# Expert row work of the first token block: one shared row counter for the u and v halves, and new pacing across the u phase and the final accumulation loop

A Trainium2 kernel in Tile, reviewed for correctness before it was run.

## The reference

~~~python
import jax, jax.numpy as jnp
from jax import lax
import numpy as np
D_MODEL = 1024
BATCH = 1
SEQ = 512
DEPTH = 1
CHUNK = 64
HEAD_DIM = 64
N_HEADS_SB = 4
N_HEADS_CH = 8
CONV_CH = 256
CONV_WIDTH = 3
N_PREV_CHUNKS = 8
BAND = (N_PREV_CHUNKS + 1) * CHUNK
REL_CLIP = 128
Q_BLOCK = 128
D_SB = N_HEADS_SB * HEAD_DIM
D_CH = N_HEADS_CH * HEAD_DIM
D_MIX = D_SB + D_CH + CONV_CH
D_IN = 3 * D_SB + 3 * D_CH + 3 * CONV_CH
N_OUT_GROUPS = D_MIX // HEAD_DIM
D_FF = ((8 * D_MODEL // 3 + 255) // 256) * 256
EPS = 1e-6
def rmsnorm(x, w):
    xf = x.astype(jnp.float32)
    y = xf * lax.rsqrt(jnp.mean(xf * xf, axis=-1, keepdims=True) + EPS)
    return (y * w.astype(jnp.float32)).astype(x.dtype)
def group_rmsnorm(y, w):
    b, s, _ = y.shape
    yg = y.astype(jnp.float32).reshape(b, s, N_OUT_GROUPS, HEAD_DIM)
    yg = yg * lax.rsqrt(jnp.mean(yg * yg, axis=-1, keepdims=True) + EPS)
    return (yg.reshape(b, s, D_MIX) * w.astype(jnp.float32)).astype(y.dtype)
def to_heads(t):
    b, s, _ = t.shape
    return t.reshape(b, s, -1, HEAD_DIM).transpose(0, 2, 1, 3)
def from_heads(t):
    b, h, s, d = t.shape
    return t.transpose(0, 2, 1, 3).reshape(b, s, h * d)
def stick_breaking_attention(q, k, v):
    b, h, s, d = q.shape
    n = s // Q_BLOCK
    qb = (q.astype(jnp.float32) * (d ** -0.5)).reshape(b, h, n, Q_BLOCK, d)
    kb = k.astype(jnp.float32).reshape(b, h, n, Q_BLOCK, d)
    vb = v.astype(jnp.float32).reshape(b, h, n, Q_BLOCK, d)
    idx = jnp.arange(Q_BLOCK)
    after_mat = (idx[:, None] > idx[None, :]).astype(jnp.float32)
    diag_mask = idx[None, :] < idx[:, None]
    out = jnp.zeros((b, h, n, Q_BLOCK, d), jnp.float32)
    carry = jnp.zeros((b, h, n, Q_BLOCK), jnp.float32)
    for o in range(n):
        z = jnp.einsum('bhnqd,bhnkd->bhnqk', qb[:, :, o:], kb[:, :, :n - o])
        log_rest = jax.nn.log_sigmoid(-z)
        if o == 0:
            log_rest = jnp.where(diag_mask, log_rest, 0.0)
        after = jnp.einsum('bhnqj,js->bhnqs', log_rest, after_mat) + carry[:, :, o:, :, None]
        w = jnp.exp(jax.nn.log_sigmoid(z) + after)
        if o == 0:
            w = jnp.where(diag_mask, w, 0.0)
        out = out.at[:, :, o:].add(jnp.einsum('bhnqk,bhnkd->bhnqd', w, vb[:, :, :n - o]))
        carry = carry.at[:, :, o:].add(jnp.sum(log_rest, axis=-1))
    return out.reshape(b, h, s, d).astype(v.dtype)
def chunked_relpos_attention(q, k, v, rel_bias):
    b, h, s, d = q.shape
    nc = s // CHUNK
    pad = N_PREV_CHUNKS * CHUNK
    qc = (q.astype(jnp.float32) * (d ** -0.5)).reshape(b, h, nc, CHUNK, d)
    kpad = jnp.pad(k, ((0, 0), (0, 0), (pad, 0), (0, 0))).reshape(b, h, nc + N_PREV_CHUNKS, CHUNK, d)
    vpad = jnp.pad(v, ((0, 0), (0, 0), (pad, 0), (0, 0))).reshape(b, h, nc + N_PREV_CHUNKS, CHUNK, d)
    band_idx = jnp.arange(nc)[:, None] + jnp.arange(N_PREV_CHUNKS + 1)[None, :]
    kb = kpad[:, :, band_idx].reshape(b, h, nc, BAND, d).astype(jnp.float32)
    vb = vpad[:, :, band_idx].reshape(b, h, nc, BAND, d).astype(jnp.float32)
    scores = jnp.einsum('bhcqd,bhckd->bhcqk', qc, kb)
    p = jnp.arange(CHUNK)[:, None]
    m = jnp.arange(BAND)[None, :]
    rel = jnp.clip(N_PREV_CHUNKS * CHUNK + p - m, -REL_CLIP, REL_CLIP) + REL_CLIP
    bias = rel_bias.astype(jnp.float32)[:, rel]
    valid = jnp.repeat(band_idx >= N_PREV_CHUNKS, CHUNK, axis=1)
    scores = jnp.where(valid[None, None, :, None, :], scores + bias[None, :, None], -jnp.inf)
    probs = jax.nn.softmax(scores, axis=-1)
    out = jnp.einsum('bhcqk,bhckd->bhcqd', probs, vb)
    return out.reshape(b, h, s, d).astype(v.dtype)
def short_conv_mixer(gate_b, gate_c, xc, conv_w):
    hc = gate_c * xc
    y = lax.conv_general_dilated(
        hc, conv_w[:, None, :].astype(hc.dtype), window_strides=(1,),
        padding=[(CONV_WIDTH - 1, 0)], dimension_numbers=('NWC', 'WIO', 'NWC'),
        feature_group_count=CONV_CH)
    return gate_b * y
def swiglu(x, w_gate, w_up, w_down):
    return (jax.nn.silu(x @ w_gate) * (x @ w_up)) @ w_down
def first_inputs(seed: int = 0) -> dict:
    key = jax.random.key(seed)
    ks = jax.random.split(key, 14)
    f32 = jnp.float32
    def gain(k, n):
        return 1.0 + 0.02 * jax.random.normal(k, (DEPTH, n), f32)
    return {
        "x": jax.random.normal(ks[0], (BATCH, SEQ, D_MODEL), f32),
        "attn_norm_w": gain(ks[1], D_MODEL),
        "w_in": jax.random.normal(ks[2], (DEPTH, D_MODEL, D_IN), f32) * D_MODEL ** -0.5,
        "q_norm_w": gain(ks[3], HEAD_DIM),
        "k_norm_w": gain(ks[4], HEAD_DIM),
        "rel_bias": 0.1 * jax.random.normal(ks[5], (DEPTH, N_HEADS_CH, 2 * REL_CLIP + 1), f32),
        "conv_w": jax.random.normal(ks[6], (DEPTH, CONV_WIDTH, CONV_CH), f32) * CONV_WIDTH ** -0.5,
        "out_norm_w": gain(ks[7], D_MIX),
        "w_out": jax.random.normal(ks[8], (DEPTH, D_MIX, D_MODEL), f32) * D_MIX ** -0.5,
        "ffn_norm_w": gain(ks[9], D_MODEL),
        "w_gate": jax.random.normal(ks[10], (DEPTH, D_MODEL, D_FF), f32) * D_MODEL ** -0.5,
        "w_up": jax.random.normal(ks[11], (DEPTH, D_MODEL, D_FF), f32) * D_MODEL ** -0.5,
        "w_down": jax.random.normal(ks[12], (DEPTH, D_FF, D_MODEL), f32) * D_FF ** -0.5,
    }
def first_block(x, attn_norm_w, w_in, q_norm_w, k_norm_w, rel_bias, conv_w, out_norm_w,
              w_out, ffn_norm_w, w_gate, w_up, w_down):
    widths = [D_SB] * 3 + [D_CH] * 3 + [CONV_CH] * 3
    split_points = [int(v) for v in np.cumsum(widths)[:-1]]
    for l in range(DEPTH):
        h = rmsnorm(x, attn_norm_w[l])
        proj = h @ w_in[l]
        (q_a, k_a, v_a, q_b, k_b, v_b, g_b, g_c, x_c) = jnp.split(proj, split_points, axis=-1)
        y_sb = from_heads(stick_breaking_attention(to_heads(q_a), to_heads(k_a), to_heads(v_a)))
        qh = rmsnorm(to_heads(q_b), q_norm_w[l])
        kh = rmsnorm(to_heads(k_b), k_norm_w[l])
        y_ch = from_heads(chunked_relpos_attention(qh, kh, to_heads(v_b), rel_bias[l]))
        y_cv = short_conv_mixer(g_b, g_c, x_c, conv_w[l])
        y = group_rmsnorm(jnp.concatenate([y_sb, y_ch, y_cv], axis=-1), out_norm_w[l])
        x = x + y @ w_out[l]
        x = x + swiglu(rmsnorm(x, ffn_norm_w[l]), w_gate[l], w_up[l], w_down[l])
    return x
CONV_CH_2 = D_MODEL
CONV_WIDTH_2 = 31
N_Q_HEADS = 16
N_KV_HEADS = 2
GROUP = N_Q_HEADS // N_KV_HEADS
ATTN_W = N_Q_HEADS * HEAD_DIM
KV_W = N_KV_HEADS * HEAD_DIM
WINDOW = 128
BLOCK = 128
ROPE_THETA = 10000.0
PEER_HEADS = 8
N_KEYS = 128
N_EXPERTS = N_KEYS * N_KEYS
PEER_DKEY = 256
PEER_DHALF = PEER_DKEY // 2
PEER_TOPK = 16
PEER_CHUNK = 128
IN_COLS = 2 * CONV_CH_2 + ATTN_W + 2 * KV_W + 2 * D_MODEL
NEG = -1e30
def rmsnorm_2(x, g):
    xf = x.astype(jnp.float32)
    y = xf * lax.rsqrt(jnp.mean(xf * xf, axis=-1, keepdims=True) + EPS)
    return (y * g.astype(jnp.float32)).astype(x.dtype)
def layernorm(x, g, b):
    xf = x.astype(jnp.float32)
    mu = jnp.mean(xf, axis=-1, keepdims=True)
    xc = xf - mu
    y = xc * lax.rsqrt(jnp.mean(xc * xc, axis=-1, keepdims=True) + EPS)
    return (y * g.astype(jnp.float32) + b.astype(jnp.float32)).astype(x.dtype)
def rope(t, positions):
    half = HEAD_DIM // 2
    inv = ROPE_THETA ** (-(jnp.arange(half, dtype=jnp.float32) * 2.0 / HEAD_DIM))
    ang = positions.astype(jnp.float32)[..., None] * inv
    cos = jnp.cos(ang)[:, :, None, :]
    sin = jnp.sin(ang)[:, :, None, :]
    tf = t.astype(jnp.float32)
    t1, t2 = tf[..., :half], tf[..., half:]
    out = jnp.concatenate([t1 * cos - t2 * sin, t2 * cos + t1 * sin], axis=-1)
    return out.astype(t.dtype)
def conformer_conv(val, gate, conv_w, conv_b, ln_g, ln_b, w_conv_out):
    u = val * jax.nn.sigmoid(gate)
    up = jnp.pad(u, ((0, 0), (CONV_WIDTH_2 - 1, 0), (0, 0)))
    y = lax.conv_general_dilated(
        up, conv_w[:, None, :], window_strides=(1,), padding="VALID",
        dimension_numbers=("NWC", "WIO", "NWC"), feature_group_count=CONV_CH_2) + conv_b
    y = jax.nn.silu(layernorm(y, ln_g, ln_b))
    return y @ w_conv_out
def swa_sink_attention(q, k, v, sinks):
    B, S = q.shape[0], q.shape[1]
    nb = S // BLOCK
    qb = q.reshape(B, nb, BLOCK, N_KV_HEADS, GROUP, HEAD_DIM)
    def band(t):
        tp = jnp.pad(t, ((0, 0), (BLOCK, 0), (0, 0), (0, 0)))
        tb = tp.reshape(B, nb + 1, BLOCK, N_KV_HEADS, HEAD_DIM)
        return jnp.concatenate([tb[:, :-1], tb[:, 1:]], axis=2)
    kb, vb = band(k), band(v)
    s = jnp.einsum("bnqhgd,bnkhd->bnhgqk", qb, kb,
                   preferred_element_type=jnp.float32) * (HEAD_DIM ** -0.5)
    qi = jnp.arange(BLOCK)[:, None]
    kj = jnp.arange(2 * BLOCK)[None, :]
    rel = qi + BLOCK - kj
    in_window = (rel >= 0) & (rel < WINDOW)
    not_pad = (kj >= BLOCK)[None] | (jnp.arange(nb)[:, None, None] > 0)
    mask = in_window[None] & not_pad
    s = jnp.where(mask[None, :, None, None], s, NEG)
    sk = sinks.astype(jnp.float32).reshape(N_KV_HEADS, GROUP)[:, :, None, None]
    m = jnp.maximum(jnp.max(s, axis=-1, keepdims=True), sk)
    e = jnp.exp(s - m)
    p = e / (jnp.sum(e, axis=-1, keepdims=True) + jnp.exp(sk - m))
    o = jnp.einsum("bnhgqk,bnkhd->bnqhgd", p.astype(v.dtype), vb)
    return o.reshape(B, S, ATTN_W)
def peer(h, w_pq, sub_keys, u_emb, v_emb):
    B, S, D = h.shape
    q = (h @ w_pq).reshape(B, S, PEER_HEADS, 2, PEER_DHALF)
    sc = jnp.einsum("bshcd,hcnd->bshcn", q, sub_keys,
                    preferred_element_type=jnp.float32)
    s_top, i_top = lax.top_k(sc, PEER_TOPK)
    cand = s_top[..., 0, :, None] + s_top[..., 1, None, :]
    cand_idx = i_top[..., 0, :, None] * N_KEYS + i_top[..., 1, None, :]
    cand = cand.reshape(B, S, PEER_HEADS, PEER_TOPK * PEER_TOPK)
    cand_idx = cand_idx.reshape(B, S, PEER_HEADS, PEER_TOPK * PEER_TOPK)
    best, pos = lax.top_k(cand, PEER_TOPK)
    expert_idx = jnp.take_along_axis(cand_idx, pos, axis=-1)
    gate = jax.nn.softmax(best, axis=-1).astype(h.dtype)
    n_chunks = (B * S) // PEER_CHUNK
    hc = h.reshape(n_chunks, PEER_CHUNK, D)
    ic = expert_idx.reshape(n_chunks, PEER_CHUNK, PEER_HEADS * PEER_TOPK)
    gc = gate.reshape(n_chunks, PEER_CHUNK, PEER_HEADS * PEER_TOPK)
    def chunk(args):
        hx, idx, g = args
        a = jax.nn.gelu(jnp.einsum("ced,cd->ce", u_emb[idx], hx), approximate=False)
        return jnp.einsum("ce,ced->cd", g * a, v_emb[idx])
    out = lax.map(chunk, (hc, ic, gc))
    return out.reshape(B, S, D)
def second_inputs(seed: int = 0) -> dict:
    key = jax.random.key(seed)
    ks = jax.random.split(key, 20)
    f32 = jnp.float32
    nrm = lambda k, shape, scale: jax.random.normal(k, shape, f32) * scale
    L = DEPTH
    return {
        "x": nrm(ks[0], (BATCH, SEQ, D_MODEL), 1.0),
        "positions": jnp.broadcast_to(jnp.arange(SEQ, dtype=jnp.int32)[None, :], (BATCH, SEQ)),
        "norm1_g": 1.0 + nrm(ks[1], (L, D_MODEL), 0.02),
        "w_in": nrm(ks[2], (L, D_MODEL, IN_COLS), D_MODEL ** -0.5),
        "b_in": nrm(ks[3], (L, IN_COLS), 0.01),
        "conv_w": nrm(ks[4], (L, CONV_WIDTH_2, CONV_CH_2), CONV_WIDTH_2 ** -0.5),
        "conv_b": nrm(ks[5], (L, CONV_CH_2), 0.01),
        "conv_ln_g": 1.0 + nrm(ks[6], (L, CONV_CH_2), 0.02),
        "conv_ln_b": nrm(ks[7], (L, CONV_CH_2), 0.01),
        "w_conv_out": nrm(ks[8], (L, CONV_CH_2, D_MODEL), CONV_CH_2 ** -0.5),
        "attn_sinks": nrm(ks[9], (L, N_Q_HEADS), 0.5),
        "w_attn_o": nrm(ks[10], (L, ATTN_W, D_MODEL), ATTN_W ** -0.5),
        "w_out": nrm(ks[11], (L, D_MODEL, D_MODEL), D_MODEL ** -0.5),
        "norm2_g": 1.0 + nrm(ks[12], (L, D_MODEL), 0.02),
        "w_peer_q": nrm(ks[13], (L, D_MODEL, PEER_HEADS * PEER_DKEY), D_MODEL ** -0.5),
        "peer_sub_keys": nrm(ks[14], (L, PEER_HEADS, 2, N_KEYS, PEER_DHALF), PEER_DHALF ** -0.5),
        "peer_u": nrm(ks[15], (L, N_EXPERTS, D_MODEL), D_MODEL ** -0.5),
        "peer_v": nrm(ks[16], (L, N_EXPERTS, D_MODEL), (PEER_HEADS * PEER_TOPK) ** -0.5),
        "final_g": 1.0 + nrm(ks[17], (D_MODEL,), 0.02),
    }
def second_block(x, positions, norm1_g, w_in, b_in, conv_w, conv_b, conv_ln_g, conv_ln_b,
              w_conv_out, attn_sinks, w_attn_o, w_out, norm2_g, w_peer_q, peer_sub_keys,
              peer_u, peer_v, final_g):
    B, S, _ = x.shape
    c0 = CONV_CH_2
    c1 = c0 + CONV_CH_2
    c2 = c1 + ATTN_W
    c3 = c2 + KV_W
    c4 = c3 + KV_W
    c5 = c4 + D_MODEL
    for l in range(DEPTH):
        h = rmsnorm_2(x, norm1_g[l])
        z = h @ w_in[l] + b_in[l]
        glu_val, glu_gate, q, k, v, g_conv, g_attn = jnp.split(z, [c0, c1, c2, c3, c4, c5], axis=-1)
        conv_out = conformer_conv(glu_val, glu_gate, conv_w[l], conv_b[l],
                                  conv_ln_g[l], conv_ln_b[l], w_conv_out[l])
        q = rope(q.reshape(B, S, N_Q_HEADS, HEAD_DIM), positions)
        k = rope(k.reshape(B, S, N_KV_HEADS, HEAD_DIM), positions)
        v = v.reshape(B, S, N_KV_HEADS, HEAD_DIM)
        attn_out = swa_sink_attention(q, k, v, attn_sinks[l]) @ w_attn_o[l]
        merged = jax.nn.sigmoid(g_conv) * conv_out + jax.nn.sigmoid(g_attn) * attn_out
        x = x + merged @ w_out[l]
        h2 = rmsnorm_2(x, norm2_g[l])
        x = x + peer(h2, w_peer_q[l], peer_sub_keys[l], peer_u[l], peer_v[l])
    return rmsnorm_2(x, final_g)
def setup_inputs(seed=0):
    out = dict(first_inputs(seed))
    for name, value in second_inputs(seed + 1).items():
        if name != "x":
            out[name + "_2"] = value
    return out
def reference(
    x, attn_norm_w, w_in, q_norm_w, k_norm_w, rel_bias, conv_w, out_norm_w, w_out, ffn_norm_w,
    w_gate, w_up, w_down, positions_2, norm1_g_2, w_in_2, b_in_2, conv_w_2, conv_b_2,
    conv_ln_g_2, conv_ln_b_2, w_conv_out_2, attn_sinks_2, w_attn_o_2, w_out_2, norm2_g_2,
    w_peer_q_2, peer_sub_keys_2, peer_u_2, peer_v_2, final_g_2,
):
    x = first_block(
        x, attn_norm_w, w_in, q_norm_w, k_norm_w, rel_bias, conv_w, out_norm_w, w_out,
        ffn_norm_w, w_gate, w_up, w_down,
    )
    return second_block(
        x, positions_2, norm1_g_2, w_in_2, b_in_2, conv_w_2, conv_b_2, conv_ln_g_2, conv_ln_b_2,
        w_conv_out_2, attn_sinks_2, w_attn_o_2, w_out_2, norm2_g_2, w_peer_q_2, peer_sub_keys_2,
        peer_u_2, peer_v_2, final_g_2,
    )
_drawn_inputs = setup_inputs
def setup_inputs(seed=0):
    import zlib
    import numpy as np
    out = dict(_drawn_inputs(seed))
    spreads = {}
    factors = {'q_norm_w': 4.404,
     'k_norm_w': 5.506,
     'out_norm_w': 3.567,
     'ffn_norm_w': 4.873,
     'norm1_g_2': 8.0,
     'b_in_2': 8.0,
     'conv_b_2': 64.0,
     'conv_ln_g_2': 64.0,
     'conv_ln_b_2': 64.0,
     'attn_sinks_2': 200.0,
     'norm2_g_2': 64.0,
     'final_g_2': 23.037}
    for name, (base, spread) in spreads.items():
        noise = np.random.default_rng([zlib.crc32(name.encode()), seed]).standard_normal(out[name].shape)
        drawn = base * np.exp(spread * noise) if base else spread * noise
        out[name] = __import__('jax').numpy.asarray(drawn.astype(out[name].dtype))
    for name, factor in factors.items():
        out[name] = (out[name] * factor).astype(out[name].dtype)
    return out
~~~

## The kernel before

This version passed the check below.

Parts that the change does not touch are left out, as marked.

~~~python
import math
from itertools import chain
from contextlib import ExitStack
import numpy as np
import concourse.bass as bass
import concourse.tile as tile
from concourse import mybir
F32 = mybir.dt.float32
F32R = mybir.dt.float32r
BF16 = mybir.dt.bfloat16
I32 = mybir.dt.int32
U32 = mybir.dt.uint32
AF = mybir.ActivationFunctionType
ALU = mybir.AluOpType
AX = mybir.AxisListType
PSUM = bass.MemoryType.PSUM
DRAM = bass.MemoryType.DRAM
P = 128
T = 512
D = 1024
KT = 8
NB = 4
EPS = 1e-6
NEG = -1e30
NFF = 22
NOCT = 16
TBB = 5
NWARM = 12
LAT = 0.2
SEQ1 = "vg01ga23gggg"
GSP = (0, 2, 4, 8)
NPOST = 2
CVG = (1, 3, 5, 7)
PRE1 = ((0,), (3, 4, 1, 2), (6,), (5, 7))
TC = 16
TD = T - P
NTC = TD // TC
NRES = 2
VORD = list(range(NOCT - 1, NOCT - 1 - NRES, -1)) + list(range(NOCT - NRES))
PAR = {}
# ... lines 41 to 46 left out
NPAR = _n
U_GLU = 24 + 8 + 66
NU_BASE = U_GLU + 42 + 24 + 16
class Clock:
# ... lines 51 to 83 left out
    def at(self, *aps):
# ... lines 85 to 90 left out
        return t
    def room(self, kind, slack, *aps):
        return lambda: max(self.free[kind] - slack, self.at(*aps) if aps else 0.0)
class Engine:
# ... lines 95 to 102 left out
class Merge:
# ... lines 104 to 111 left out
    def fill(self, lane):
        while self.queue[lane] and sum(e[2] == lane for e in self.active) < self.width[lane]:
            self.active.append([self.clk.free["PE"], self.queue[lane].pop(0), lane])
    @staticmethod
    def when(e):
        return e[0]() if callable(e[0]) else e[0]
    def side(self):
        s = min(self.active, key=self.when)
        try:
            r = next(s[1])
# ... lines 122 to 126 left out
    def run(self, gen):
# ... lines 128 to 130 left out
        for x in top():
            if isinstance(x, tuple):
                while any(e[2] in x for e in self.active):
                    self.side()
            elif callable(x):
                while not x():
                    self.side()
            else:
                while self.active and min(map(self.when, self.active)) <= max(self.clk.free["PE"], x):
                    self.side()
        return out[0]
def body(tc, a):
    nc = tc.nc
    clk = Clock()
    V, S, G, PE = (Engine(clk, k, e) for k, e in (("V", nc.vector), ("S", nc.scalar), ("G", nc.gpsimd),
                                                  ("PE", nc.tensor)))
    at, room = clk.at, clk.room
    with ExitStack() as ctx:
        ctx.enter_context(tc.manual_schedule())
        def mkpool(stack, name, **k):
            return stack.enter_context(tc.tile_pool(name=name, bufs=1, **k))
# ... lines 152 to 155 left out
        def slot(name, dt=F32):
            return ap.tile([P, KT, T], dt, tag="slot", name=name, bufs=2)
        dr = mkpool(ctx, "dr", space=DRAM)
        preload = lambda i: nc.scalar.preload_act_table_set(i)
        xT = cst.tile([P, KT, T], F32, name="xT")
        x_in = a["x_t"].rearrange("p (k t) -> p k t", k=KT)
        par = cst.tile([P, NPAR], F32, name="par")
# ... lines 163 to 167 left out
        ones = cst.tile([P, P], F32, name="ones")
        V.memset(ones, 1.0)
        nones = cst.tile([P, P], F32, name="nones")
        V.memset(nones, -1.0)
        half = cst.tile([P, 64], F32, name="half")
        V.memset(half, -0.5)
        ident = cst.tile([P, P], F32, name="ident")
        G.affine_select(ident, ones, pattern=[[1, P]], base=0, channel_multiplier=-1,
                        compare_op=ALU.is_equal, fill=0.0)
        ntri = cst.tile([P, P], F32, name="ntri")
        G.affine_select(ntri, nones, pattern=[[-1, P]], base=0, channel_multiplier=1,
                        compare_op=ALU.is_ge, fill=0.0)
        AHEAD = 2
        NU = NU_BASE + 256
# ... lines 182 to 191 left out
        def feed(upto_unit):
            upto_unit = min(upto_unit, NU)
            while st["split"] < upto_unit:
                i = st["split"]
                while st["dma"] < min(i + 3, NU):
                    j = st["dma"]
                    t, n = src(j)
                    raws[j // 2] = wp.tile([P, 2, D], F32, tag="raw", name=f"raw{j}", bufs=2)
# ... lines 200 to 212 left out
                hi = wp.tile([P, D], F32R, tag="whi", name=f"w{i}h", bufs=3)
                lo = wp.tile([P, D], F32R, tag="wlo", name=f"w{i}l", bufs=3)
# ... lines 215 to 250 left out
        NPS = 8
        def t2(name, dt=F32):
            return wk.tile([P, T], dt, tag="t2", name=name, bufs=NT2)
        def pmm(name):
            return psm.tile([P, T], F32, tag="ps", name=name, bufs=NPS)
# ... lines 256 to 277 left out
        def sumsq(acc, xk, k, name, E=V):
            if k == 0:
                acc = hx.tile([P, T], F32, tag="acc", name=name + "acc")
# ... lines 281 to 286 left out
        def rms_steps(acc, name, out):
# ... lines 288 to 294 left out
            v = hx.tile([P, 2, NB], F32, tag="r4", name=name + "v", bufs=2)
# ... lines 296 to 301 left out
            r = t2("lnr") if name == "ln" else hx.tile([P, T], F32, tag="rt", name=name + "r", bufs=1)
# ... lines 303 to 312 left out
        preload("natural_log_exp_and_others")
        mg = Merge(clk, at=4, sb=3, ln=1, cv=1, cg=1, ls=1, rw=1)
        run = mg.run
        y_tok = [t2(f"y{k}").rearrange("p (b d) -> p b d", b=NB) for k in range(KT)]
        ys = [None] * KT
        def group_norm(*gs):
            st_ = []
            for g in gs:
# ... lines 321 to 323 left out
                s_ = wk.tile([P, 3, NB], F32, tag="gst", name=f"gst{g}", bufs=6)
# ... lines 325 to 338 left out
        Q = {}
        def sb_head(h):
            q, k = Q[f"qa{h // 2}"], Q[f"ka{h // 2}"]
            rows = slice((h % 2) * 64, (h % 2) * 64 + 64)
            wts = {}
            carry = None
            for kb in (3, 2, 1, 0):
# ... lines 346 to 348 left out
                zz = z[:, c0:]
                PE.matmul(zz, k[rows, c0:c0 + P], q[rows, c0:], start=True, stop=True)
                ab = t2(f"ab{h}{kb}")
                S.activation(ab[:, c0:], zz, AF.Abs)
# ... lines 353 to 387 left out
        def load_tb(h):
            if h < 8:
                tbs[h] = wk.tile([P, 256], F32, tag="tb", name=f"tb{h}", bufs=TBB)
                nc.sync.dma_start(tbs[h], a["tb"][h])
                G.memset(tbs[h][0:64, 192:256], NEG)
        def ch_head(h):
            q, k = qb_t[h // 2], kb_t[h // 2]
            rows = slice((h % 2) * 64, (h % 2) * 64 + 64)
            tb = tbs.pop(h)
            sm = wk.tile([P, 2, NB], F32, tag="sm", name=f"sm{h}", bufs=5)
            for qb in range(NB):
                nk = (qb + 1) * P
                near = min(nk, 256)
                far = nk - near
                sc = psd(f"sc{h}{qb}")
                PE.matmul(sc[:, :nk], q[rows, qb * P:(qb + 1) * P], k[rows, :nk], start=True, stop=True)
                s = t2(f"s{h}{qb}")
                rq = qkr[:, 0, h, qb:qb + 1]
# ... lines 406 to 408 left out
                m = wk.tile([P, 1], F32, tag="m", name=f"m{h}{qb}", bufs=8)
# ... lines 410 to 457 left out
        qkr = wk.tile([P, 2, 8, NB], F32, name="qkr")
        qkw = cst.tile([P, 1], F32, name="qkw")
        V.scalar_tensor_tensor(qkw, pc("qn"), 0.125, pc("kn"), ALU.mult, ALU.mult)
        bsel = wk.tile([P, 2], F32, name="bsel")
# ... lines 462 to 477 left out
        def qk_stat(s, i, sq):
# ... lines 479 to 482 left out
            tmp = wk.tile([P, NB, 2], F32, tag="qkv", name=f"qkv{s}{i}", bufs=2)
# ... lines 484 to 501 left out
        def block1():
# ... lines 503 to 505 left out
            for x in SEQ1:
                if x == "a":
# ... lines 508 to 516 left out
                    for h in range(4):
                        mg.spawn("sb", sb_head(h))
                elif x == "v":
                    for b, o in enumerate((yield from v_proj(512, "vb", hs))):
                        if first:
# ... lines 522 to 525 left out
                        vb.append(t)
                elif x in "0123":
                    i = int(x)
                    if i == 0:
# ... lines 530 to 612 left out
        cos_t = wk.tile([P, T], F32, name="cos_t")
        sin_t = wk.tile([P, T], F32, name="sin_t")
        hpi = wk.tile([P, 1], F32, name="hpi")
        V.memset(hpi, math.pi / 2)
        def rope_tables():
            yield clk.free["PE"] + 10.0
            pi_ = wk.tile([P, T], I32, tag="t2", name="posi", bufs=NT2)
# ... lines 620 to 628 left out
            for c in (c1, c2, c3):
                V.scalar_tensor_tensor(ang, kf, -c, ang, ALU.mult, ALU.add)
            V.tensor_scalar(ang, ang, 3.1415925, -3.1415925, ALU.min, ALU.max)
            S.activation(sin_t, ang, AF.Sin)
            S.activation(ang, ang, AF.Abs)
# ... lines 634 to 638 left out
        perm = wk.tile([P, P], F32, name="perm")
# ... lines 640 to 644 left out
        identb = wk.tile([P, P], BF16, name="identb")
        V.tensor_copy(identb, ident)
        band = wk.tile([P, 2, 4 * P], BF16, name="band")
        zb = wk.tile([P, P], BF16, name="zb")
        V.memset(zb, 0.0)
        for c in range(8):
            blk = band[:, c // 4, (c % 4) * P:(c % 4 + 1) * P]
            if c == 0:
                V.memset(blk, NEG)
            elif c % 2 == 0:
                G.affine_select(blk, zb, pattern=[[1, P]], base=0, channel_multiplier=-1,
                                compare_op=ALU.is_gt, fill=NEG)
# ... lines 657 to 659 left out
        nsk = wk.tile([P, 16], F32, name="nsk")
        V.tensor_scalar(nsk, pc("sinks", 0, 16), -1.0, None, ALU.mult)
        onesd = wk.tile([P, P], F32, name="onesd")
# ... lines 663 to 665 left out
        def conv31(i, u):
# ... lines 667 to 671 left out
            for s in range(1, 31):
                if E is V:
                    if s == 30:
                        V.tensor_copy(acc[:, :s], sm[:, :s])
                    V.scalar_tensor_tensor((sm if s < 30 else acc)[:, s:], u[:, :T - s], w(30 - s), sm[:, s:],
                                           ALU.mult, ALU.add)
                    yield room("V", 1.0)
                else:
                    t = t2(f"cvt{i}{s}")
                    S.activation(t[:, s:], u[:, :T - s], AF.Copy, scale=w(30 - s))
                    G.tensor_tensor(acc[:, s:], acc[:, s:], t[:, s:], ALU.add)
                    yield room("G", 2.5)
            cys[i] = acc
            if e in s1:
# ... lines 686 to 690 left out
        def layer_norm():
# ... lines 692 to 700 left out
            for i in range(KT):
                (V, G)[i % 2].tensor_tensor(cys[i], cys[i], mu, ALU.subtract)
                acc = sumsq(acc, cys[i], i, "ln")
                yield room("V", 1.0)
            lr = []
            yield from rms_steps(acc, "ln", lr)
            for i in range(KT):
                V.scalar_tensor_tensor(cys[i], cys[i], pc("ln_g", i), lr[1], ALU.mult, ALU.mult)
                S.activation(cys[i], cys[i], AF.Silu, bias=pc("ln_b", i))
                cs.append(split(cys[i], f"cs{i}", lo_eng=(V, G)[i % 2]))
                yield room("V", 1.0)
            s1.clear()
            cys.clear()
# ... lines 714 to 733 left out
        def swa(i):
            q, k = q2[i], kt2[0]
            oq = t2(f"oq{i}")
            for n, (pr, e) in enumerate(((0, 0), (0, 1), (1, 0), (1, 1))):
                rows = slice(e * 64, e * 64 + 64)
                head = 2 * i + e
                sc = psd(f"w{i}{n}")
                sv = sc.rearrange("p (b k) -> p b k", b=2)
                PE.matmul(sc, identb, band[:, pr], start=True, stop=False, skip_group_check=True)
                for b in range(2):
                    qb = 2 * pr + b
                    k0 = max(qb - 1, 0) * P
                    PE.matmul(sv[:, b, (P if qb == 0 else 0):], q[rows, qb * P:(qb + 1) * P],
                              k[rows, k0:(qb + 1) * P], start=False, stop=True, skip_group_check=True)
                m = wk.tile([P, 6, 2], F32, tag="m2", name=f"m2{i}{n}", bufs=8)
                sink = nsk[:, head:head + 1].to_broadcast([P, 2])
                V.tensor_reduce(m[:, 0], sv, axis=AX.X, op=ALU.max, negate=True)
                V.scalar_tensor_tensor(m[:, 1], m[:, 0], 0.125, sink, ALU.mult, ALU.min)
                V.tensor_tensor(m[:, 2], m[:, 1], sink, ALU.subtract)
                S.activation(m[:, 3], m[:, 2], AF.Exp)
# ... lines 754 to 787 left out
        def block2():
# ... lines 789 to 801 left out
            def some(upto_):
                while len(gates_) < upto_:
                    i = len(gates_)
                    n, base = (("ga", 34), ("gc", 26))[i // 8]
# ... lines 806 to 830 left out
                    V.scalar_tensor_tensor(u, u, pc("b_in", i), sg, ALU.add, ALU.mult)
                    mg.spawn("cg" if i in CVG else "cv", conv31(i, u))
                yield from some(GSP[i2 // 2])
            yield from some(16 - NPOST)
            yield ("at",)
            for t, c in gates_[:KT]:
                S.activation(t, t, AF.Sigmoid, bias=pc("b_in", c))
            ga = [g[0] for g in gates_[:KT]]
            mg.spawn("ln", layer_norm())
            for i in range(KT):
                o = yield from linear(os_, f"ao{i}")
                V.tensor_tensor(ga[i], ga[i], o, ALU.mult)
            os_.clear()
            yield from some(16)
            ns.clear()
            yield ("cv", "cg", "ln")
            gc = [g[0] for g in gates_[KT:]]
            for t, c in gates_[KT:]:
                S.activation(t, t, AF.Sigmoid, bias=pc("b_in", c))
            gates_.clear()
            ms = []
            for i in range(KT):
                oc = yield from linear(cs, f"co{i}")
                t = gc[i]
                V.tensor_tensor(t, t, oc, ALU.mult)
                V.tensor_tensor(t, t, ga[i], ALU.add)
                ga[i] = gc[i] = None
                ms.append(split(t, f"ms{i}"))
            cs.clear()
            return (yield from residual(ms, "wo2", "norm2", hp))
        hp = []
        acc = run(block2())
        cos_t = sin_t = None
        ph.close()
        ph = ExitStack()
        pps.close()
        NPS = 6
        psm = mkpool(pps, "psm2", space=PSUM)
        h2p = ExitStack()
        h2pool = mkpool(h2p, "h2p", side="right")
        rowp = mkpool(ctx, "rowp")
        wk = mkpool(ph, "wk2")
        NT2 = 7
        h2 = []
        h2tok = psm.tile([P, D], F32, name="h2tok")
        def norm2():
            h2h = h2pool.tile([P, KT, TD], F32R, name="h2h")
            h2l = h2pool.tile([P, KT, TD], F32R, name="h2l")
            for k in range(KT):
                t = t2(f"h2n{k}")
                S.activation(t, xT[:, k, :], AF.Copy, scale=pc("norm2", k))
                G.tensor_tensor(t, t, rr[1], ALU.mult)
                S.activation(h2h[:, k], t[:, P:], AF.Copy)
                G.tensor_tensor(h2l[:, k], t[:, P:], h2h[:, k].bitcast(F32), ALU.subtract)
                h2.append((h2h[:, k], h2l[:, k]))
                yield at(t) + 1.0
                PE.transpose(h2tok[:, k * P:(k + 1) * P], t[:, :P], ident)
                yield room("G", 1.0)
        NROW = 4
        eid = rowp.tile([P, P], I32, name="eid")
        eg = rowp.tile([P, P], F32, name="eg")
        ea = rowp.tile([P, P], F32, name="ea")
        bufs_ = []
        fetched = [0]
        def row_buf(n):
            return bufs_[n % NROW]
        def fetch_row(upto):
            while fetched[0] < min(upto, 2 * P):
                n = fetched[0]
                t = a["vn"] if n >= P else a["un"]
                nc.gpsimd.indirect_dma_start(row_buf(n), None, t,
                                             bass.IndirectOffsetOnAxis(ap=eid[:, n % P:n % P + 1], axis=0))
                start = max(clk.free["G"], at(row_buf(n), eid))
                clk.free["G"] = start + 1.2
                clk.put(row_buf(n), start + 5.0)
                fetched[0] += 1
        def u_rows():
            for n in range(P):
                fetch_row(n + NROW)
                r = row_buf(n)
                yield room("V", 0.3, r)
                V.tensor_tensor_reduce(r, r, h2tok, 1.0, 0.0, ALU.mult, ALU.add, ea[:, n:n + 1])
            S.activation(ea, ea, AF.Gelu)
            V.tensor_tensor(ea, ea, eg, ALU.mult)
        def v_row(n):
            fetch_row(P + n + NROW)
            r, yt = row_buf(P + n), yts[0]
            if n == 0:
                V.tensor_scalar(yt, r, ea[:, 0:1], None, ALU.mult)
            else:
                V.scalar_tensor_tensor(yt, r, ea[:, n:n + 1], yt, ALU.mult, ALU.add)
        iota = wk.tile([P, P], F32, name="iota")
        G.iota(iota, pattern=[[1, P]], base=0, channel_multiplier=0, allow_small_or_imprecise_dtypes=True)
        iota2 = wk.tile([P, P, 2], BF16, name="iota2")
        V.tensor_copy(iota2, iota[:, :, None].to_broadcast([P, P, 2]))
        stop_ = wk.tile([P, 2, NB, 8, 16], F32, name="stop_")
        itop_ = wk.tile([P, 2, NB, 8, 16], BF16, name="itop_")
        iu = wk.tile([P, NB, 16], U32, name="iu")
        IJG = wk.tile([P, NB, 3, P], F32, name="IJG")
        iota16 = wk.tile([P, 16, 16], BF16, name="iota16")
        V.tensor_copy(iota16, iota[:, 0:16, None].to_broadcast([P, 16, 16]))
        def top16(vals, idx, x):
            V.max(vals[:, 0:8], x)
            V.max_index(idx[:, 0:8], vals[:, 0:8], x)
            V.match_replace(x, vals[:, 0:8], x, -3.0e38)
            V.max(vals[:, 8:16], x)
            V.max_index(idx[:, 8:16], vals[:, 8:16], x)
        skeys = []
        def load_sk(h):
            if h < 8:
                skeys.append(wk.tile([P, 2, P], F32, tag="sk", name=f"skeys{h}", bufs=2))
                nc.sync.dma_start(skeys[-1], a["sk"].rearrange("p (l n) -> p l n", l=16)[:, 2 * h:2 * h + 2])
        load_sk(0)
        load_sk(1)
        def head_lists(h, qs):
            sk = skeys.pop(0)
            load_sk(h + 2)
            yield at(*qs)
            for c in range(2):
                s_ = psd(f"sk{h}{c}")
                for b in range(NB):
                    PE.matmul(s_[:, b * P:(b + 1) * P], qs[c][:, b * P:(b + 1) * P], sk[:, c, :],
                              start=True, stop=True)
                sc = t2(f"skc{h}{c}")
                S.activation(sc, s_, AF.Copy)
                yield room("V", 1.5, sc)
                for b in range(NB):
                    top16(stop_[:, c, b, h], iu[:, b], sc[:, b * P:(b + 1) * P])
                    yield room("V", 1.5)
                V.tensor_copy(itop_[:, c, :, h], iu)
        NFULL = 3
        NC1 = NFULL * 16
        NCAND = NC1 + (16 - NFULL) * 4
        def block_best(b):
            s0, s1 = stop_[:, 0, b], stop_[:, 1, b]
            ca = wk.tile([P, 8, NCAND], F32, tag="ca", name=f"ca{b}", bufs=1)
            for rows, cols, part in ((slice(0, NFULL), 16, ca[:, :, :NC1]), (slice(NFULL, 16), 4, ca[:, :, NC1:])):
                n = rows.stop - rows.start
                V.tensor_tensor(part.rearrange("p h (i j) -> p h i j", j=cols),
                                s0[:, :, rows, None].to_broadcast([P, 8, n, cols]),
                                s1[:, :, None, :cols].to_broadcast([P, 8, n, cols]), ALU.add)
            best = wk.tile([P, 2, 8, 16], F32, tag="best", name=f"best{b}", bufs=1)
            pos = wk.tile([P, 5, 8, 16], U32, tag="pos", name=f"pos{b}", bufs=1)
            for h in range(8):
                top16(best[:, 0, h], pos[:, 0, h], ca[:, h])
                yield room("V", 1.5)
            V.tensor_tensor(best[:, 1], best[:, 0], best[:, 0, :, 0:1].to_broadcast([P, 8, 16]), ALU.subtract)
            S.activation(best[:, 1], best[:, 1], AF.Exp)
            for k, (n, op) in enumerate(((4, ALU.logical_shift_right), (15, ALU.bitwise_and),
                                         (2, ALU.logical_shift_right), (3, ALU.bitwise_and))):
                V.tensor_scalar(pos[:, 1 + k], pos[:, 0], n, None, op)
            far = wk.tile([P, 8, 16], F32, tag="far", name=f"far{b}", bufs=1)
            V.tensor_scalar(far, pos[:, 0], float(NC1), None, ALU.is_ge)
            d = wk.tile([P, 2, 8, 16], F32, tag="dpos", name=f"dpos{b}", bufs=1)
            V.scalar_tensor_tensor(d[:, 0], pos[:, 3], float(NFULL - NC1 // 4), pos[:, 1], ALU.add, ALU.subtract)
            V.tensor_tensor(d[:, 1], pos[:, 4], pos[:, 2], ALU.subtract)
            V.tensor_tensor(d, d, far[:, None].to_broadcast([P, 2, 8, 16]), ALU.mult)
            ab = wk.tile([P, 2, 8, 16], BF16, tag="pab", name=f"pab{b}", bufs=1)
            V.tensor_tensor(ab, d, pos[:, 1:3], ALU.add)
            yield room("V", 1.5)
            for c in range(2):
                for h in (slice(0, 4), slice(4, 8)):
                    eq = wk.tile([P, 4, 16, 16], BF16, tag="eq", name=f"eq{b}{c}{h.start}", bufs=1)
                    V.tensor_tensor(eq, ab[:, c, h, None, :].to_broadcast([P, 4, 16, 16]),
                                    iota16[:, None].to_broadcast([P, 4, 16, 16]), ALU.is_equal)
                    V.tensor_tensor(eq, eq, itop_[:, c, b, h, :, None].to_broadcast([P, 4, 16, 16]), ALU.mult)
                    for n in (8, 4, 2):
                        V.tensor_tensor(eq[:, :, :n], eq[:, :, :n], eq[:, :, n:2 * n], ALU.add)
                    V.tensor_tensor(IJG[:, b, c].rearrange("p (h k) -> p h k", h=8)[:, h], eq[:, :, 0], eq[:, :, 1],
                                    ALU.add)
                    yield room("V", 1.5)
            sm = wk.tile([P, 2, 8], F32, tag="bsum", name=f"bsum{b}", bufs=1)
            V.tensor_reduce(sm[:, 0], best[:, 1], axis=AX.X, op=ALU.add)
# ... lines 1004 to 1006 left out
            if b == 0:
                V.scalar_tensor_tensor(eid, IJG[:, 0, 0], float(P), IJG[:, 0, 1], ALU.mult, ALU.add)
                V.tensor_copy(eg, IJG[:, 0, 2])
                mg.spawn("rw", u_rows())
            yield room("V", 1.5)
        g_dr = dr.tile([NOCT, P, NTC, 8, TC], F32, name="g_dr")
        a_dr = [dr.tile([P, 8, TD], F32, name=f"a_dr{o}") for o in range(NOCT - NRES)]
        def gates():
            TG, GLAG = 8, 2.5
            gates_on[0] = True
            for b in range(1, NB):
# ... lines 1018 to 1021 left out
                ijb = wk.tile([P, 5, P], BF16, tag="ijb", name=f"ijb{b}", bufs=2)
                rest = wk.tile([P, P], F32, tag="grest", name=f"grest{b}", bufs=1)
                S.activation(ijb[:, 0:3], pt[:, :3 * P].rearrange("p (c t) -> p c t", c=3), AF.Copy)
                V.tensor_tensor(rest, pt[:, 2 * P:3 * P], ijb[:, 2], ALU.subtract)
                S.activation(ijb[:, 3], rest, AF.Copy)
                V.tensor_tensor(ijb[:, 4], rest, ijb[:, 3], ALU.subtract)
                yield room("V", 2.0, ijb)
                def hots(t0):
                    shape = [P, TG // 2, P, 2]
                    col = lambda c: (ijb[:, c, t0:t0 + TG].rearrange("p (a e) -> p a e", e=2)[:, :, None, :]
                                     .to_broadcast(shape))
                    tiles = [wk.tile(shape, BF16, tag=f"hot{c}", name=f"hot{c}_{b}{t0}", bufs=1 if c == 1 else 2)
                             for c in range(5)]
                    for c in range(5):
                        if c < 2:
                            V.tensor_tensor(tiles[c], iota2[:, None].to_broadcast(shape), col(c), ALU.is_equal)
                        else:
                            V.tensor_tensor(tiles[c], tiles[1], col(c), ALU.mult)
                        yield room("V", 2.0)
                    return tiles
                nxt = yield from hots(0)
                for t0 in range(0, P, TG):
                    cur_t = nxt
                    if t0 + TG < P:
                        nxt = yield from hots(t0 + TG)
                    if t0 % TC == 0:
                        stage = wk.tile([P, P, TC], F32, tag="stage", name=f"stage{b}{t0}", bufs=2)
                    for t4 in range(0, TG, 4):
                        yield at(*cur_t) + GLAG
                        gp = psd(f"gp{b}{t0}{t4}").rearrange("p (t j) -> p t j", t=4)
                        for t in range(4):
                            o, e = divmod(t4 + t, 2)
                            for c in (4, 3, 2):
                                PE.matmul(gp[:, t], cur_t[0][:, o, :, e], cur_t[c][:, o, :, e], start=c == 4,
                                          stop=c == 2)
                        t = (t0 + t4) % TC
                        S.activation(stage[:, :, t:t + 4].rearrange("p j t -> p t j"), gp, AF.Copy)
                    if (t0 + TG) % TC == 0:
                        n = ((b - 1) * P + t0) // TC
                        nc.scalar.dma_start(g_dr[:, :, n].rearrange("o i j t -> i o j t"),
                                            stage.rearrange("p (o j) t -> p o j t", o=NOCT))
        aocts = {}
        acts = []
        def peer_u():
            mg.spawn("ln", rms_steps(acc, "n4", rr))
            for h in range(8):
                qs = []
                for c in range(2):
                    o = yield from linear(hp, f"pq{h}{c}")
                    if h + c == 0:
                        yield ("ln",)
                        mg.spawn("ln", norm2())
                    t = t2(f"pqs{h}{c}")
                    V.tensor_tensor(t, o, rr[1], ALU.mult)
                    qs.append(t)
                mg.spawn("ls", head_lists(h, qs))
            yield ("ln",)
            hp.clear()
            cur_n.clear()
            for i in range(2):
                s_ = slot(f"last{i}").rearrange("p k t -> p (k t)")
                acts.append(s_[:, :KT * TD].rearrange("p (k t) -> p k t", k=KT))
                bufs_.append(s_[:, KT * TD:])
            bufs_.extend(rowp.tile([P, D], F32, name=f"row{i}") for i in range(NROW - 2))
            for b in range(NB):
                mg.spawn("ls", block_best(b))
            mg.spawn("ls", gates())
            for o in range(NOCT):
                ao = acts[o % 2]
                if o >= NOCT - NRES:
                    aocts[o] = ao
                for j in range(8):
                    if o == NOCT - 1 and j == 4:
                        yield ("ls",)
                        last_phase()
                    if o == NOCT - 1 and j == 7:
                        yield ("rw",)
                        first_v.append(weighted(0, 0))
                    r = yield from linear(h2, f"u{o}{j}")
                    S.activation(ao[:, j], r[:, P:], AF.Gelu)
                if o < NOCT - NRES:
                    nc.scalar.dma_start(a_dr[o], ao)
        octs = {}
        yts = []
        def last_phase():
            nonlocal wk, ph, NT2
            ph.close()
            ph = ExitStack()
            ctx.enter_context(ph)
            wk = mkpool(ph, "wk3")
            NT2 = 12
            yts.append(wk.tile([P, D], F32, name="yt"))
            fetch_g(0)
        def fetch_g(n):
            if n < NOCT:
                go = wk.tile([P, NTC, 8, TC], F32, tag="goct", name=f"goct{n}", bufs=2)
                nc.sync.dma_start(go, g_dr[VORD[n]])
                octs[n] = go
        def fetch_a(n):
            if n < NOCT and VORD[n] not in aocts:
                aocts[VORD[n]] = acts[(n + 1) % 2]
                nc.sync.dma_start(aocts[VORD[n]], a_dr[VORD[n]])
        def weighted(n, j):
            ao, go = aocts[VORD[n]], octs[n]
            w, h, l = t2(f"wv{n}{j}"), t2(f"wv{n}{j}h", F32R), t2(f"wv{n}{j}l", F32R)
            d = slice(P, T)
            V.tensor_tensor(w[:, d].rearrange("p (c t) -> p c t", c=NTC),
                            ao[:, j].rearrange("p (c t) -> p c t", c=NTC), go[:, :, j, :], ALU.mult)
            S.activation(h[:, d], w[:, d], AF.Copy)
            V.tensor_tensor(l[:, d], w[:, d], h[:, d].bitcast(F32), ALU.subtract)
            if n == 0 and j == 0:
                S.activation(l[:, :P], ident, AF.Copy, scale=0.0)
            return h, l
        first_v = []
        run(peer_u())
        h2.clear()
        h2p.close()
        pps.close()
        psm = mkpool(ctx, "psm3", space=PSUM)
        psd = pmm = lambda name: psm.tile([P, T], F32, tag="acc", name=name, bufs=8)
        acc8 = [psm.tile([P, T], F32, tag="acc", name=f"acc{m}", bufs=8) for m in range(KT)]
        def mix(m, q, first, last):
            wh, wl, vh, vl = q
            c = slice(m * P, (m + 1) * P)
            d = slice(P, T)
            e = slice(0, T) if first else d
            PE.matmul(acc8[m][:, e], vh[:, c], wl[:, e], start=first, stop=False)
            PE.matmul(acc8[m][:, d], vl[:, c], wh[:, d], start=False, stop=False)
            PE.matmul(acc8[m][:, d], vh[:, c], wh[:, d], start=False, stop=last)
        NLAST, LAG = 3, 2
        rows = [0]
        yt = yts[0]
        for n in range(NOCT):
            fetch_g(n + 1)
            fetch_a(n + 1)
            for j in range(8 if n < NOCT - 1 else 8 - NLAST):
                q = (first_v.pop() if first_v else weighted(n, j)) + unit()
                while rows[0] < min(P, 4 + (n * 8 + j) * 66 // 64):
                    v_row(rows[0])
                    rows[0] += 1
                for m in range(KT):
                    mix(m, q, n == 0 and j == 0, False)
            if n < NOCT - 1:
                del octs[n], aocts[VORD[n]]
        qs = [weighted(NOCT - 1, j) + unit(1) for j in range(8 - NLAST, 8)]
        sqs = []
        for m in range(KT + LAG):
            if m < KT:
                for q in qs[:-1]:
                    mix(m, q, False, False)
            m -= LAG
            if m < 0:
                continue
            PE.matmul(acc8[m][:, :P], yt[:, m * P:(m + 1) * P], ident, start=False, stop=False)
            mix(m, qs[-1], False, True)
            V.tensor_tensor(xT[:, m, :], xT[:, m, :], acc8[m], ALU.add)
            sqs.append(t2(f"finsq{m}"))
            S.activation(sqs[m], xT[:, m, :], AF.Square)
            if 0 < m < KT - 2:
                G.tensor_tensor(sqs[0], sqs[0], sqs[m], ALU.add)
            if m % 3 == 2:
                S.activation(xT[:, m, :], xT[:, m, :], AF.Copy, scale=pc("final", m))
        V.tensor_tensor(sqs[0], sqs[0], sqs[KT - 2], ALU.add)
        acc8 = None
        for _ in rms_steps((sqs[0], sqs[-1]), "fin", rr):
            pass
        out = a["out"].rearrange("p (k t) -> p k t", k=KT)
        for m in range(KT):
            if m % 3 == 2:
                G.tensor_tensor(xT[:, m, :], xT[:, m, :], rr[1], ALU.mult)
            else:
                V.scalar_tensor_tensor(xT[:, m, :], xT[:, m, :], pc("final", m), rr[1], ALU.mult, ALU.mult)
            (nc.sync, nc.scalar)[m % 2].dma_start(out[:, m], xT[:, m, :])
def units_of(w):
    K, M = w.shape
    return list(w.reshape(K // P, P, M // P, P).transpose(2, 0, 1, 3).reshape(-1, 8, P, P)
                .transpose(0, 2, 1, 3).reshape(-1, P, 1024))
def units_nat(w):
    K, M = w.shape
    per = 1024 // M
    return list(w.reshape(K // (P * per), per, P, M).transpose(0, 2, 1, 3).reshape(-1, P, 1024))
def pair(us):
    return np.stack(us).reshape(-1, 2, P, 1024).transpose(0, 2, 1, 3).reshape(-1, P, 2048)
def col(v):
    return np.asarray(v).reshape(-1, P).T
def layout(inp):
    f = {k: np.asarray(v) for k, v in inp.items()}
    w1 = f["w_in"][0]
    us = []
    qb, kb, gb = units_of(w1[:, 768:1280]), units_of(w1[:, 1280:1792]), units_of(w1[:, 2304:3072])
    for x in SEQ1:
        if x == "a":
            us += units_of(w1[:, 0:512]) + units_nat(w1[:, 512:768])
        elif x == "v":
            us += units_nat(w1[:, 1792:2304])
        elif x == "g":
            us.append(gb.pop(0))
        else:
            us += [qb[int(x)], kb[int(x)]]
    us += units_of(f["w_out"][0])
    ga, up = units_of(f["w_gate"][0]), units_of(f["w_up"][0])
    for g, u in zip(ga, up):
        us += [g, u]
    us += units_of(f["w_down"][0])
    hperm = np.stack([np.arange(8), 8 + np.arange(8)], 1).reshape(-1)
    fperm = (hperm[:, None] * 64 + np.arange(64)).reshape(-1)
    w2, b2 = f["w_in_2"][0], f["b_in_2"][0]
    val, gate = units_of(w2[:, :1024]), units_of(w2[:, 1024:2048])
    us += units_of(w2[:, 3072:3200])
    us += units_of(w2[:, 3200:3328])
    uq = units_of(w2[:, 2048:3072][:, fperm])
    gg = units_of(w2[:, 4352:5376]) + units_of(w2[:, 3328:4352])
    done = 0
    for i in range(0, 8, 2):
        us += [uq[i], uq[i + 1], val[i], gate[i], val[i + 1], gate[i + 1]] + gg[done:GSP[i // 2]]
        done = GSP[i // 2]
# ... lines 1238 to 1252 left out
    put("qn", np.tile(f["q_norm_w"][0], 2)[:, None])
    put("kn", np.tile(f["k_norm_w"][0], 2)[:, None])
# ... lines 1255 to 1268 left out
    put("inv", np.tile(inv, 4)[:, None])
    put("sinks", np.broadcast_to(f["attn_sinks_2"][0][hperm], (P, 16)))
    un, vn = f["peer_u_2"][0], f["peer_v_2"][0]
    u = f["peer_u_2"][0].reshape(P, P, KT, P).transpose(1, 3, 2, 0).reshape(64, 2, P, 1024)
    v = f["peer_v_2"][0].reshape(P, P, D).transpose(1, 0, 2).reshape(NOCT, 8, P, 1024)
    v = v[VORD].reshape(64, 2, P, 1024)
    return dict(
# ... lines 1276 to 1281 left out
def kernel(**inputs):
# ... lines 1283 to 1286 left out
    for name, v in layout(inputs).items():
        v = np.ascontiguousarray(v)
        arrays[f"in_{name}"] = v
        aps[name] = nc.dram_tensor(f"in_{name}", v.shape, mybir.dt.from_np(v.dtype), kind="ExternalInput").ap()
    aps["out"] = nc.dram_tensor("out_t", (P, KT * T), F32, kind="ExternalOutput").ap()
# ... lines 1292 to 1297 left out
~~~

## The change

The 256 gathered rows of the first token block (128 dot products with `peer_u`, then 128 weighted sums of `peer_v`) become one sequence driven by `row_step` and a shared counter `rows`. The wait for the `rw` lane near the end of the u phase is dropped, so TensorE does not stall for late u rows. Rows not done by then are spread over the final accumulation loop, at a rate computed from the count `row0` reached at its start.

~~~diff
--- before.py
+++ after.py
@@ -903,23 +903,28 @@
                 start = max(clk.free["G"], at(row_buf(n), eid))
                 clk.free["G"] = start + 1.2
                 clk.put(row_buf(n), start + 5.0)
                 fetched[0] += 1
+        rows = [0]
+        def row_step():
+            n = rows[0]
+            rows[0] += 1
+            fetch_row(n + NROW)
+            r, e = row_buf(n), ea[:, n % P:n % P + 1]
+            if n < P:
+                V.tensor_tensor_reduce(r, r, h2tok, 1.0, 0.0, ALU.mult, ALU.add, e)
+            elif n == P:
+                V.tensor_scalar(yts[0], r, e, None, ALU.mult)
+            else:
+                V.scalar_tensor_tensor(yts[0], r, e, yts[0], ALU.mult, ALU.add)
+            if n == P - 1:
+                S.activation(ea, ea, AF.Gelu)
+                V.tensor_tensor(ea, ea, eg, ALU.mult)
         def u_rows():
-            for n in range(P):
-                fetch_row(n + NROW)
-                r = row_buf(n)
-                yield room("V", 0.3, r)
-                V.tensor_tensor_reduce(r, r, h2tok, 1.0, 0.0, ALU.mult, ALU.add, ea[:, n:n + 1])
-            S.activation(ea, ea, AF.Gelu)
-            V.tensor_tensor(ea, ea, eg, ALU.mult)
-        def v_row(n):
-            fetch_row(P + n + NROW)
-            r, yt = row_buf(P + n), yts[0]
-            if n == 0:
-                V.tensor_scalar(yt, r, ea[:, 0:1], None, ALU.mult)
-            else:
-                V.scalar_tensor_tensor(yt, r, ea[:, n:n + 1], yt, ALU.mult, ALU.add)
+            while rows[0] < P:
+                fetch_row(rows[0] + NROW)
+                yield room("V", 0.3, row_buf(rows[0]))
+                row_step()
         iota = wk.tile([P, P], F32, name="iota")
         G.iota(iota, pattern=[[1, P]], base=0, channel_multiplier=0, allow_small_or_imprecise_dtypes=True)
         iota2 = wk.tile([P, P, 2], BF16, name="iota2")
         V.tensor_copy(iota2, iota[:, :, None].to_broadcast([P, P, 2]))
@@ -1094,9 +1099,8 @@
                     if o == NOCT - 1 and j == 4:
                         yield ("ls",)
                         last_phase()
                     if o == NOCT - 1 and j == 7:
-                        yield ("rw",)
                         first_v.append(weighted(0, 0))
                     r = yield from linear(h2, f"u{o}{j}")
                     S.activation(ao[:, j], r[:, P:], AF.Gelu)
                 if o < NOCT - NRES:
@@ -1148,18 +1152,16 @@
             PE.matmul(acc8[m][:, e], vh[:, c], wl[:, e], start=first, stop=False)
             PE.matmul(acc8[m][:, d], vl[:, c], wh[:, d], start=False, stop=False)
             PE.matmul(acc8[m][:, d], vh[:, c], wh[:, d], start=False, stop=last)
         NLAST, LAG = 3, 2
-        rows = [0]
-        yt = yts[0]
+        row0, yt = rows[0], yts[0]
         for n in range(NOCT):
             fetch_g(n + 1)
             fetch_a(n + 1)
             for j in range(8 if n < NOCT - 1 else 8 - NLAST):
                 q = (first_v.pop() if first_v else weighted(n, j)) + unit()
-                while rows[0] < min(P, 4 + (n * 8 + j) * 66 // 64):
-                    v_row(rows[0])
-                    rows[0] += 1
+                while rows[0] < min(2 * P, row0 + 4 + (n * 8 + j) * (2 * P - row0) // (8 * NOCT - 12)):
+                    row_step()
                 for m in range(KT):
                     mix(m, q, n == 0 and j == 0, False)
             if n < NOCT - 1:
                 del octs[n], aocts[VORD[n]]
~~~

## The check

The check is the build for the chip, then a run in the instruction-level simulator with its race detector on. The run must end, and the outputs must be finite and agree with the reference within bounds. The ways it can end:

A. it passes
B. a data race: two accesses to the same memory (SBUF, PSUM or DRAM) that nothing orders, a PSUM bank conflict among them
C. a semaphore race: a wait that different increments can meet, or an increment or clear that is not ordered with a wait and can change what the wait sees
D. deadlock or hang: instructions wait on each other for ever, whether the build finds the cycle, the simulator stops, or the run times out
E. NaN or inf turns up in an output or on the way
F. wrong values: finite, but they differ from the reference by more than the check allows
G. a read of memory that was never written or still holds another tile's data, or an access out of bounds
H. the build refuses the kernel: no space, an operand or instruction that the hardware rules do not allow, or a check of the builder such as low-precision accumulation
I. the chip stops the program with an error

## The review, before the run

**Row buffers.** `fetch_row(n + NROW)` fetches at most row n+3, whose slot is `(n+3) % 4`, the slot of row n-1. Row n-1 has already been issued, so the gather is ordered behind its reader. The second fetch inside `row_step` does nothing, because `fetched` is already there. Crossing from u to v keeps this, since the old `P + n` is the new n. Safe.

**Index and gate columns.** `eid[:, n % P]` and `ea[:, n % P]` match the old columns. The `Gelu` and the multiply by `eg` are issued after row 127 and before row 128, on the same tile. Safe.

**`yts[0]`.** It is touched only for n >= P. `u_rows` stops at P, so those rows come only from the final loop, after `last_phase()`. Row 128 writes the whole tile before row 129 reads it. Safe.

**Row counts.** With R = 256 - row0, the bound is `row0 + 4 + k*R//116`, with k from 0 to 124. At k = 116 it is row0 + 4 + R, which exceeds 256 and is clipped. All rows finish before `yt` feeds the closing matmuls. With row0 = 128 the rate is about 1.10 rows per step, against 1.03 before. Safe.

**Abandoned generator.** The visible end of `run` returns without draining lanes. After `run(peer_u())` a suspended `u_rows` is not resumed, so no row is done twice. The u-row buffers live in `ap` and `rowp`, and `ea`, `eid` and `eg` in `rowp`; neither is the pool that `last_phase` closes. Safe.

**`h2tok`.** This deserves the least trust. It is `psm.tile([P, D], F32, name="h2tok")` from `psm2`: 4 KiB per partition, two banks beside the six of `NPS = 6`. After `run(peer_u())` come `pps.close()` and `psm3`, whose `acc` tag has `bufs=8`. Those eight one-bank tiles take all of PSUM, including the two banks of `h2tok`.

The old `yield ("rw",)` put every u row's read of `h2tok` before that close. Now nothing does. The new `if n < P` branch in `row_step` can run `V.tensor_tensor_reduce(r, r, h2tok, ...)` inside the final loop. Four rows are issued before the first `mix`, and the rest after `acc8` starts being written. Any row0 below 128 therefore reads a tile whose pool is gone.

**Can row0 be below 128?**
- By the Trainium skill's VectorE page, a 1024-element fp32 operation with a PSUM input takes about 1.2 us, so 128 u rows need about 150 us.
- The 240 one-hot operations of `gates` take about 0.6 us each, near 145 us. Three more `block_best` calls add perhaps 75 us.
- `gates` yields `room("V", 2.0)` while rows yield `room("V", 0.3, ...)`. `side` picks the smallest time, so the rows are nearly starved until `ls` ends.
- Afterwards each gather is modelled at 5 us behind whatever GpSimd has queued. With four buffers that is about 2 us per row, or about 260 us for 128 rows.
- The u phase is about 490 us of 384-column matmuls plus about 60 us for the gates. Row work starts around 45 us in and is starved for about 220 us, which leaves about 290 us.

The margin is thin, and VectorE's share of the weight splitting is in omitted lines. A `row0` variable is useful only if it can be less than P. No visible line closes this.

**Form of failure.** With leftover rows, the first fault should be a read through a released tile whose banks belong to the accumulators. It could instead surface as a builder refusal, a PSUM race, or a slot cycle between `acc8` and the late readers. If the lane happens to finish, the version is correct.

**Numerics.** Row arithmetic and order are unchanged.

Chances: A 0.34, B 0.09, C 0.01, D 0.07, E 0.01, F 0.03, G 0.35, H 0.09, I 0.01.

Forecast: G

## The result

The version deadlocked.

~~~text
DeadlockException: Deadlock detected!
Tile raw314_16388 (needed by I-16389, InstDMACopy from kernel.py::210) is waiting for a slot of tag 'raw' of pool 'wp' (bufs=2); all of that tag's slots are held by raw310_16214, raw312_16301.
Tile w311h_16350 (needed by I-16352, InstActivation from kernel.py::101) is waiting for a slot of tag 'whi' of pool 'wp' (bufs=3); all of that tag's slots are held by w308h_16216, w309h_16257, w310h_16303.
If the tiles on a line above must be live at the same time, raise bufs= for their tag or give some of them another tag.
  line 1294, in kernel: with tile.TileContext(nc) as tc:
~~~

## The repair

A later version passed the same check. Against the failing version:

~~~diff
--- before.py
+++ after.py
@@ -867,18 +867,19 @@
         NPS = 6
         psm = mkpool(pps, "psm2", space=PSUM)
         h2p = ExitStack()
         h2pool = mkpool(h2p, "h2p", side="right")
         rowp = mkpool(ctx, "rowp")
         wk = mkpool(ph, "wk2")
         NT2 = 7
         h2 = []
         h2tok = psm.tile([P, D], F32, name="h2tok")
+        h2t = [h2tok]
         def norm2():
             h2h = h2pool.tile([P, KT, TD], F32R, name="h2h")
             h2l = h2pool.tile([P, KT, TD], F32R, name="h2l")
             for k in range(KT):
                 t = t2(f"h2n{k}")
                 S.activation(t, xT[:, k, :], AF.Copy, scale=pc("norm2", k))
                 G.tensor_tensor(t, t, rr[1], ALU.mult)
                 S.activation(h2h[:, k], t[:, P:], AF.Copy)
                 G.tensor_tensor(h2l[:, k], t[:, P:], h2h[:, k].bitcast(F32), ALU.subtract)
@@ -905,19 +906,19 @@
                 clk.put(row_buf(n), start + 5.0)
                 fetched[0] += 1
         rows = [0]
         def row_step():
             n = rows[0]
             rows[0] += 1
             fetch_row(n + NROW)
             r, e = row_buf(n), ea[:, n % P:n % P + 1]
             if n < P:
-                V.tensor_tensor_reduce(r, r, h2tok, 1.0, 0.0, ALU.mult, ALU.add, e)
+                V.tensor_tensor_reduce(r, r, h2t[0], 1.0, 0.0, ALU.mult, ALU.add, e)
             elif n == P:
                 V.tensor_scalar(yts[0], r, e, None, ALU.mult)
             else:
                 V.scalar_tensor_tensor(yts[0], r, e, yts[0], ALU.mult, ALU.add)
             if n == P - 1:
                 S.activation(ea, ea, AF.Gelu)
                 V.tensor_tensor(ea, ea, eg, ALU.mult)
         def u_rows():
             while rows[0] < P:
@@ -1109,18 +1110,21 @@
         yts = []
         def last_phase():
             nonlocal wk, ph, NT2
             ph.close()
             ph = ExitStack()
             ctx.enter_context(ph)
             wk = mkpool(ph, "wk3")
             NT2 = 12
             yts.append(wk.tile([P, D], F32, name="yt"))
+            h2t.append(wk.tile([P, D], F32, name="h2s"))
+            S.activation(h2t[1], h2tok, AF.Copy)
+            del h2t[0]
             fetch_g(0)
         def fetch_g(n):
             if n < NOCT:
                 go = wk.tile([P, NTC, 8, TC], F32, tag="goct", name=f"goct{n}", bufs=2)
                 nc.sync.dma_start(go, g_dr[VORD[n]])
                 octs[n] = go
         def fetch_a(n):
             if n < NOCT and VORD[n] not in aocts:
                 aocts[VORD[n]] = acts[(n + 1) % 2]
~~~

## Which parts matter

Each of these was run through the same check:

- only the part of the repair at lines 876 to 876 (from `def norm2():`) of the failing version: deadlocked, as before
- the repair without its part at lines 914 to 914 (from `V.tensor_tensor_reduce(r, r, h2tok, 1.0, 0.0, ALU.mult, ALU.add, e)`) of the failing version: deadlocked, as before
- the repair without its part at lines 1118 to 1118 (from `fetch_g(0)`) of the failing version: deadlocked, as before

## Why

**The fault.** The change removes `yield ("rw",)` and lets `row_step` run leftover u rows in the final loop. Those rows still read `h2tok`, a tile of the PSUM pool `psm2`, although `psm3` now needs its banks.

**Banks.** `h2tok` is `[P, D]` F32, 4 KiB per partition, which is two of the eight 2 KiB banks. `psm2` uses the other six (`NPS = 6`). After `pps.close()`, `acc8` takes eight one-bank tiles. Two of them must therefore land on the banks of `h2tok`; which two is not shown. A tile is released only after all its accessors, so a later read keeps `h2tok` held.

**Code order.**
1. `norm2` writes `h2tok`, and `u_rows` reads it during the u phase.
2. Trip n=0, j=0 of the final loop issues four rows. Then `mix` writes all eight `acc8` tiles for the first time.
3. Later trips issue further rows. With R = 256 - row0 the bound is `row0 + 4 + k*R//116`, so about one or two rows come per trip. Any leftover u row past the fourth reads `h2tok` here.

The waiter is the first matmul into `acc8`, and it stands earlier in code. It waits for `h2tok`, whose last reader stands later.

**The message.**
- `NU_BASE` is 98 + 42 + 24 + 16 = 180. The u phase takes 128 units, so the first v unit is 308. With one unit per trip, w308, w309 and w310 belong to j = 0, 1 and 2.
- Each unit is read by matmuls into all eight accumulators. While those are blocked, none of the three can be released, and tag `whi` has three slots.
- w311h is first written after them in code, so it waits.
- raw310 holds units 310 and 311, so it waits on w311h. raw312 waits behind it, and raw314 then finds both `raw` slots taken. The `raw` line is a consequence of the `whi` line.
- The cycle closes if the late u rows on VectorE stand behind work that needs w311h or a later unit.

The PSUM wait is not in the tool text. It follows from the code and from the repair.

**The repair.** In `last_phase`, called before `pps.close()`, `S.activation(h2t[1], h2tok, AF.Copy)` copies the tile to SBUF as `h2s`. `del h2t[0]` makes `h2t[0]` that copy, and `row_step` reads `h2t[0]`. Every read of `h2tok` now precedes the first `mix`, and the late rows read SBUF. This is a cure: the rows still run late, with the same data, and no longer hold PSUM.

**Parts.** The part that sets up the list `h2t`, run alone, deadlocked. Leaving out the `row_step` line deadlocked, because late rows still read `h2tok`. Leaving out the `last_phase` part deadlocked, because `h2t[0]` is still `h2tok`. The list only carries the switch; the copy and the changed read work together. The row counts, `% P` columns and pacing formula are untouched by the repair. Raising `bufs` for `raw` or `whi`, as the message suggests, is not run.

**Not settled.** The value of `row0` is not shown. More than four leftover u rows is an inference, since four or fewer would all be issued before the first `mix`. The exact VectorE instruction that blocks the late rows is not shown either, because the bodies of `unit` and part of `feed` are left out.

## On a chip

The build stops, so no program from this version reached a chip. If the same waits were emitted, TensorE would wait for a VectorE read that itself waits for TensorE, and the run would hang; this rests on the code. Without those waits, the Trainium skill's PSUM page says that a TensorE write and a VectorE read in one bank and quadrant at once raise a collision error and give wrong data; neither case was run.

## The review in hindsight

The review named the cause: late rows read `h2tok` after its banks pass to `acc8`, because `yield ("rw",)` is gone. It chose G, and gave D 0.07 although it listed "a slot cycle between `acc8` and the late readers" as one possible form.

The step that went wrong is "the first fault should be a read through a released tile whose banks belong to the accumulators". It assumed that closing the pool in Python code frees the tile. Release depends on all accessors, so a tile with a later reader is still held and the new tile's first writer waits.

The review had the order needed to see this: "Four rows are issued before the first `mix`, and the rest after `acc8` starts being written." That places the waiter before the reader that would free it. Counting on would have pointed to D: each unit feeds all eight accumulators, `whi` has three slots, so the weight stream stops after three v units while the remaining u rows are spread over later trips.

The timing estimate left open whether rows remain. The point that a `row0` variable is useful only if it can be below P was the better evidence, and the outcome agrees with it.

## What to carry to other kernels

When a change removes a join and lets work run past the closing of a pool, list every tile of that pool which the late work still reads. A late reader keeps its tile held, so if the first writer of the reusing tile comes earlier in code and the late reader depends on that writer's progress, the build deadlocks. The slots in the message may be only the back-pressure: here the two weight tags were named, and the cure was to copy a PSUM operand to SBUF before its pool closed and to have the late rows read that copy.
